# A change to a kernel

A Trainium2 kernel in raw Bass. Each change is traced through the code before it is run; then its result is given, and at the end why.

## The inputs

From the reference program:

~~~python
D_MODEL = 1024
BATCH = 1
SEQ = 256
DEPTH = 2
N_MIXERS = 2
N_POOL_LAYERS = (DEPTH + 1) // 2
N_GDN_LAYERS = DEPTH // 2
PLE_DIM = 256
D_FF = 4 * D_MODEL
POOL_WINDOWS = (2, 4, 8, 16)
N_POOL_GROUPS = len(POOL_WINDOWS)
POOL_GROUP = D_MODEL // N_POOL_GROUPS
GDN_HEADS = 8
GDN_HEAD_DIM = 128
GDN_KEY_DIM = GDN_HEADS * GDN_HEAD_DIM
GDN_VAL_DIM = GDN_HEADS * GDN_HEAD_DIM
GDN_CONV_DIM = 2 * GDN_KEY_DIM + GDN_VAL_DIM
GDN_IN_DIM = GDN_CONV_DIM + GDN_VAL_DIM + 2 * GDN_HEADS
CONV_WIDTH = 4
CHUNK = 64
DEEPNORM_ALPHA = (2.0 * DEPTH) ** 0.25
DEEPNORM_BETA = (8.0 * DEPTH) ** -0.25
LN_EPS = 1e-5
RMS_EPS = 1e-6
L2_EPS = 1e-6
DEPTH_2 = 1
HEAD_DIM = 64
N_NSA_HEADS = 8
N_NSA_KV = 2
NSA_GROUP = N_NSA_HEADS // N_NSA_KV
N_FOX_HEADS = 8
D_NSA = N_NSA_HEADS * HEAD_DIM
D_FOX = N_FOX_HEADS * HEAD_DIM
D_MIX = D_NSA + D_FOX
D_KV = N_NSA_KV * HEAD_DIM
D_PROJ = D_NSA + 6 * D_KV + 3 * N_NSA_HEADS + 3 * D_FOX + N_FOX_HEADS
CMP_BLOCK = 32
CMP_STRIDE = 16
TOP_K = 4
def setup_inputs(seed=0):
    out = dict(first_inputs(seed))
    for name, value in second_inputs(seed + 1).items():
        if name != "x":
            out[name + "_2"] = value
    return out
def setup_inputs(seed=0):
    import zlib
    import numpy as np
    out = dict(_drawn_inputs(seed))
    spreads = {}
    factors = {'gdn_norm_w': 4.139,
     'ple_gate_b': 6.258,
     'pe_cmp_k_2': 5.227,
     'b_router_2': 2.832,
     'b_up_2': 8.0,
     'b_down_2': 8.0,
     'ln_ple_2': 139.926,
     'ln_f_2': 22.457}
    for name, (base, spread) in spreads.items():
        noise = np.random.default_rng([zlib.crc32(name.encode()), seed]).standard_normal(out[name].shape)
        drawn = base * np.exp(spread * noise) if base else spread * noise
        out[name] = __import__('jax').numpy.asarray(drawn.astype(out[name].dtype))
    for name, factor in factors.items():
        out[name] = (out[name] * factor).astype(out[name].dtype)
    return out
~~~

## The kernel

This version passes the check below. Parts that the changes do not touch are left out, as marked.

~~~python
from contextlib import ExitStack
import numpy as np
import concourse.bass as bass
from concourse import mybir
F32 = mybir.dt.float32
F32R = mybir.dt.float32r
I32 = mybir.dt.int32
ALU = mybir.AluOpType
ACT = mybir.ActivationFunctionType
AX = mybir.AxisListType
P = 128
SEQ = 256
TILES = SEQ // P
D = 1024
KT = D // P
HEADS = 8
DFF = 4096
STEP = 512
# ... lines 19 to 32 left out
PASSES = 4
BIG = 1e30
# ... lines 35 to 46 stand in the diff
        "cmp_part_psum", "cmp_hid_psum", "fox_rows1_psum", "cmp_kv_psum", "fox_rows0_psum", "cmp_score_psum", "cmp_pT_psum", "cmp_o_psum", "router_psum",
        "router_rank_psum", "router_wT_psum", "router_ids_psum", "router_sorted_psum",
# ... lines 49 to 58 stand in the diff
        "cmp_part", "cmp_hv4", "att_kf", "cmp_kcc", "cmp_vblk", "fox_bias", "cmp_diff", "cmp_prob", "cmp_pT", "cmp_o",
        "router_top", "router_chosen", "router_rank", "router_weight", "router_perm", "router_wT", "router_ids",
        "router_sorted",
# ... lines 62 to 69 stand in the diff
def shape_tables():
    p = np.arange(P)[:, None]
    c = np.arange(P)[None, :]
    t = {}
    t["ident"] = (p == c)
# ... lines 75 to 94 left out
    bias = np.where(ok, -d, 0.0).reshape(P, 1, 2, 1, 16) * slopes.reshape(1, 2, 1, 4, 1)
    valid = np.broadcast_to(ok.reshape(P, 1, 2, 1, 16), bias.shape)
    t["cmp_bias"] = np.where(valid, bias, -BIG).reshape(P, -1)
# ... lines 98 to 131 left out
    at, where = 0, {}
# ... lines 133 to 160 left out
    for n, (c0, cn) in enumerate(ATT_COLS):
# ... lines 162 to 230 left out
def build(nc, places, tokens, weights, experts, rows, expert_b, b_down, ple_in, small, tables, bands, parts, heads_rows, out):
    with ExitStack() as ctx:
# ... lines 233 to 235 left out
        def sem(name):
            if name not in sems:
                sems[name] = ctx.enter_context(nc.semaphore(name))
            return sems[name]
# ... lines 240 to 258 left out
        ps = ctx.enter_context(nc.psum_tensor("ps", [P, 4, 1024], F32))
# ... lines 260 to 265 left out
        ident, ones, upto = table("ident"), table("ones"), table("upto")
# ... lines 267 to 275 left out
        def view(flat, shape):
            if len(shape) == 1:
                return flat
            names = "abcd"[:len(shape)]
            return flat.rearrange(f"p ({' '.join(names)}) -> p {' '.join(names)}", **{n: s for n, s in zip(names, shape)})
# ... lines 281 to 287 left out
        def fill(sp, name, slot, after=None, count=0, width=UNIT):
# ... lines 289 to 314 left out
        def flag_up(name):
            e = next(e for e in FLAGS if name in FLAGS[e])
            assert FLAGS[e][flags_up[e]] == name, (name, FLAGS[e][flags_up[e]])
            flags_up[e] += 1
            return sem(f"{e}_flags")
        def flag(name):
            e = next(e for e in FLAGS if name in FLAGS[e])
            return sem(f"{e}_flags"), FLAGS[e].index(name) + 1
        chained = {"v": 0, "a": 0}
        def link(eng, ins, which="v"):
            chained[which] += 1
            ins.then_inc(sem("chain_" + which), 1)
            eng.wait_ge(sem("chain_" + which), chained[which])
        V, A, G, T = nc.vector, nc.scalar, nc.gpsimd, nc.tensor
# ... lines 329 to 346 left out
            sp.dma_start(tab[:, later_at:eps_at], tables[:, later_at:eps_at]).then_inc(sem("small_loaded"), 16)
            sp.dma_start(par[:], small).then_inc(sem("small_loaded"), 16)
# ... lines 349 to 355 left out
        def v_layer_norm(v, tag, produce, gain, bias, meanwhile=None):
# ... lines 357 to 374 left out
            v.sem_inc(sem("row_used"), 1 if bias in EARLY else 2)
        def a_layer_norm(a, tag, t):
            a.wait_ge(sem(f"norm_var{t}"), count(LAYER_NORMS, tag))
            A.activation(std[:, t:t + 1], mv[:, t, 1:2], ACT.Sqrt, bias=eps(EPS5)).then_inc(sem(f"norm_std{t}"), 1)
# ... lines 379 to 387 left out
        def a_rms_norm(a, tag, t, ready=None, least=0):
# ... lines 389 to 391 left out
            A.activation(std[:, t:t + 1], mv[:, t, 1:2], ACT.Sqrt, bias=eps(EPS6), scale=1.0 / D).then_inc(sem(f"norm_std{t}"), 1)
        def pe_keep_running(bank_, columns):
            for n in range(columns // 256):
                T.matmul(bank_[:, 0:256], ident, tab[:, 0:256], start=True, stop=True, skip_group_check=True)
        def pe_transpose(pe, t, src, ready, least, pair=None, idle=None):
# ... lines 397 to 522 left out
        MLP_CHUNKS, MLP_BUFFERS, MLP_SPLIT_SLOT = 8 * MLP_STEPS, 4, 4
        GDN_UNITS, GDN_FIRST = 8, MLP_CHUNKS
# ... lines 525 to 534 left out
        def sp_mlp(sp, layer):
            ups = weights[places["unit"][f"mlp{layer}_up0"]:places["unit"][f"mlp{layer}_up0"] + 2 * MLP_STEPS]
            ups = ups.rearrange("(i j m) p n -> i j m p n", j=2, m=2)
            with sp.Fori(0, MLP_STEPS // 2 - 1) as i:
                for j in range(2):
                    sp.wait_ge(sem("part_low"), CHUNKS_BEFORE[layer] + 16 * i + 8 * j + 4)
                    sp.dma_start(ring[:, 2 * j, :], ups[i + 1, j, 0]).then_inc(unit_full[2 * j], 16)
                    sp.wait_ge(sem("part_low"), CHUNKS_BEFORE[layer] + 16 * i + 8 * j + 12)
# ... lines 543 to 552 left out
        def pe_mlp(pe, layer):
            mlp_base[layer] = taken[:4]
            base = CHUNKS_BEFORE[layer]
            def weights_of(g, buffer):
                pe.wait_ge(sem("part_low"), base + g + 1)
# ... lines 558 to 614 left out
        def v_part_low(v, chunk, raw, buffer):
            v.wait_ge(sem("part_high"), chunk + 1)
            high, low = split_buffer(MLP_SPLIT_SLOT, buffer)
            V.tensor_tensor(low, raw, high, ALU.subtract).then_inc(sem("part_low"), 1)
# ... lines 619 to 658 left out
        def a_part_high(a, chunk, raw, buffer):
            if not isinstance(chunk, int) or chunk >= MLP_BUFFERS:
                a.wait_ge(sem("part_used"), chunk - MLP_BUFFERS + 1)
            A.copy(split_buffer(MLP_SPLIT_SLOT, buffer)[0], raw).then_inc(sem("part_high"), 1)
# ... lines 663 to 701 left out
        qkvT = scratch(0, 24, SEQ)
# ... lines 703 to 705 left out
        beta, g_in, g_log, g_abs, g_dec, gc, exp_gc, bg, g_ea = (
# ... lines 707 to 710 left out
        slot01 = ring[:, 0:2, :].rearrange("p a b -> p (a b)")
        slot23 = ring[:, 2:4, :].rearrange("p a b -> p (a b)")
        def heads16(flat):
            return flat.rearrange("p (h t c) -> p h t c", h=HEADS, t=TILES)
        LT, TI, TT, PR = (slot01[:, 2048 * n:2048 * (n + 1)] for n in range(4))
        spread_beta, spread_gate, spread_k, spread_q = LT, TI, TT, PR
        DEC, QKT, VB = (slot23[:, 2048 * n:2048 * (n + 1)] for n in range(3))
        LT, KBG, KD = slot23[:, 6144:8192], LT[:, 0:1024], LT[:, 1024:2048]
# ... lines 719 to 727 left out
        NEAR = 4
        def tile_of(flat, t):
            return heads16(flat)[:, :, t, :]
# ... lines 731 to 734 left out
        def half(flat, g):
            return flat[:, 1024 * g:1024 * (g + 1)]
# ... lines 737 to 742 left out
        def gdn_chunk(n, c):
            return GDN_FIRST + 4 * (n - 1) + c
        def gdn_raw(n, c):
            return ring[:, n % 4, c * CHUNK:(c + 1) * CHUNK]
        def pe_gdn_in(pe):
            def parts(n, c):
                pe.wait_ge(sem("part_low"), gdn_chunk(n, c) + 1)
# ... lines 750 to 762 left out
            pe.wait_ge(sem("small_loaded"), 32)
# ... lines 764 to 768 left out
            m.then_inc(flag_up("gdn_ba_psum"), 1)
            pe.wait_ge(sem("gdn_x_low"), TILES)
            for n in range(1, 6):
                if n == 3:
# ... lines 773 to 778 left out
                    m.then_inc(flag_up("gdn_rows_psum"), 1)
# ... lines 780 to 822 left out
        def sp_gdn_rows_out(sp):
            sp.wait_ge(sem("gdn_rows"), 2)
            sp.dma_start(heads_rows[0:2].rearrange("n (h c) -> h n c", h=HEADS), rowsT.rearrange("p n t c -> p n (t c)"))\
              .then_inc(sem("gdn_rows_kept"), 16)
        def sp_gdn_spread(sp, n, to, done="gdn_spread"):
            sp.dma_start(to, heads_rows[n:n + 1, :].to_broadcast((P, HEADS * SEQ))).then_inc(sem(done), 16)
        def sp_gdn_rows_in(sp):
            sp.wait_ge(sem("gdn_rows_kept"), 16)
            sp.wait_ge(sem("part_low"), gdn_chunk(4, 3) + 1)
            sp_gdn_spread(sp, 0, spread_gate)
            sp_gdn_spread(sp, 1, spread_beta)
        def sp_gdn_norms(sp):
            for i, n in enumerate((1, 0)):
                sp.wait_ge(sem("gdn_rnorm"), i + 1)
                for row_ in range(2):
                    to = heads_rows[2 + n, 4 * SEQ * row_:4 * SEQ * (row_ + 1)].rearrange("(j c) -> j c", j=4)
                    sp.dma_start(to, root[row_:row_ + 97:32, n, :]).then_inc(sem("gdn_rows_kept"), 16)
            sp.wait_ge(sem("part_low"), gdn_chunk(5, 3) + 1)
            sp.wait_ge(sem("gdn_rows_kept"), 16 + 4 * 16)
# ... lines 842 to 844 left out
        def a_gdn_in(a):
# ... lines 846 to 855 left out
            a.wait_ge(sem("small_loaded"), 32)
# ... lines 857 to 862 left out
            A.activation(g_log, g_abs, ACT.Ln, bias=eps(ONE)).then_inc(flag_up("gdn_log"), 1)
            def taps(n):
                if n == 0:
                    a.wait_ge(sem("gdn_in_psum"), 1)
                else:
                    a.wait_ge(sem("part_used"), gdn_chunk(n + 1, 0))
                for b in range(4):
                    m = A.activation(qkvT[:, 4 * n + b, :], ps[:, n % 4, b * SEQ:(b + 1) * SEQ], ACT.Copy,
                                     scale=conv_w[:, 4 * n + b, 3:4])
                m.then_inc(sem("gdn_tap"), 1)
            def silu(n):
                a.wait_ge(sem("gdn_conv"), n + 1)
                A.activation(qkvT[:, 4 * n:4 * n + 4, :], qkvT[:, 4 * n:4 * n + 4, :], ACT.Silu).then_inc(sem("gdn_qkv"), 1)
            def roots():
                for i, n in enumerate((1, 0)):
                    a.wait_ge(sem("gdn_sum_psum"), i + 1)
                    A.activation(root[:, n, :], ps[:, 0, 512 * n:512 * n + SEQ], ACT.Sqrt, bias=eps(EPS6 if n else EPS6_128),
                                 scale=1.0 if n else float(P)).then_inc(sem("gdn_root"), 1)
            for n in range(6):
# ... lines 882 to 886 left out
                if n == 2:
                    a.wait_ge(sem("gdn_rows"), 1)
                    A.activation(exp_gc, gc, ACT.Exp).then_inc(flag_up("gdn_exp_gc"), 1)
# ... lines 890 to 896 left out
            for half_ in (1, 0):
                a.wait_ge(sem("gdn_diff"), 2 - half_)
                A.activation(half(DEC, half_), half(DEC, half_), ACT.Exp).then_inc(sem("gdn_exp"), 1)
            a.wait_ge(sem("part_used"), gdn_chunk(GDN_UNITS, 0))
            A.activation(z_silu, ps[:, 2:4, :], ACT.Silu).then_inc(flag_up("gdn_z"), 1)
        def v_gdn_in(v):
# ... lines 903 to 911 left out
            v.wait_ge(sem("small_loaded"), 32)
            link(v, V.tensor_scalar(neg_upto, upto, -1.0, BIG, ALU.add, ALU.mult))
            v.wait_ge(*flag("gdn_ba_psum"))
# ... lines 915 to 924 left out
            for n in range(6):
# ... lines 926 to 935 left out
                if n == 1:
                    v.wait_ge(*flag("gdn_rows_psum"))
# ... lines 938 to 945 left out
            V.tensor_tensor(bg, beta, exp_gc, ALU.mult).then_inc(flag_up("gdn_bg"), 1)
        def pe_gdn_inverse(pe):
            def far(t, name, lhs, rhs):
                for h in range(HEADS):
                    out_ = ps[:, 2 + t, h * P:(h + 1) * P]
                    if rhs is None:
                        m = T.transpose(out_, lhs[:, h, t * P:(t + 1) * P], ident)
                    else:
                        m = T.matmul(out_, lhs[:, h, t * P:(t + 1) * P], rhs[:, h, t * P:(t + 1) * P], start=True, stop=True)
                m.then_inc(flag_up(f"gdn_{name}{t}_psum"), 1)
# ... lines 956 to 969 left out
            def T_products(l):
                for t in range(TILES):
                    pe.wait_ge(*flag(f"gdn_TT{l - 1}_{t}"))
                    pe.wait_ge(*flag(f"gdn_P{l}_{t}"))
                    near_product(l, "T", t, near_TT, near_P)
            pe.wait_ge(sem("gdn_conv"), 6)
            pe.wait_ge(sem("gdn_root"), 2)
            pe.wait_ge(sem("gdn_unit"), 2)
            for t in range(TILES):
# ... lines 979 to 982 left out
                                     skip_group_check=True)
# ... lines 984 to 1010 stand in the diff
                    for j in (0, 2):
                        m = T.matmul(near_psum(0, t)[quarters[j + 1], 32 * h:32 * h + 32],
# ... lines 1013 to 1020 stand in the diff
                for h in range(HEADS):
                    at = slice(32 * h, 32 * h + 32)
                    T.matmul(near_psum(1, t)[quarters[1], at], near_TT[quarters[1], t, at], near_P[quarters[1], t, at],
                             start=True, stop=True, skip_group_check=True)
                    for j in (0, 2):
# ... lines 1026 to 1033 stand in the diff
                    at = slice(64 * h, 64 * h + 64)
                    m = T.matmul(ps[high, 0, 512 * t + 64 * h:512 * t + 64 * h + 64], system(LT, h, t)[low, high], mid_T[low, t, at],
                                 start=True, stop=True, skip_group_check=True)
                m.then_inc(flag_up(f"gdn_P6_{t}_psum"), 1)
            pe.wait_ge(*flag("gdn_diag_low"))
# ... lines 1039 to 1046 left out
        def a_gdn_inverse(a):
            def copy_P(l):
                for t in range(TILES):
                    a.wait_ge(*flag(f"gdn_P{l}_{t}_psum"))
                    A.copy(near_P[:, t, :], near_psum(0, t)).then_inc(flag_up(f"gdn_P{l}_{t}"), 1)
            def scaled_v(t):
                a.wait_ge(*flag(f"gdn_v{t}_psum"))
                for h in range(HEADS):
# ... lines 1055 to 1076 stand in the diff
                    m = A.copy(heads16(TT)[rows_, :, :, rows_].rearrange("p h t c -> p t h c"),
                               near_TT[rows_, :, :].rearrange("p t (h c) -> p t h c", h=HEADS))
                m.then_inc(flag_up(f"gdn_diag_{name}"), 1)
        def v_gdn_inverse(v):
            v.wait_ge(sem("gdn_spread"), 32)
            for half_ in (1, 0):
                for h in range(4 * half_, 4 * half_ + 4):
                    for t in range(TILES):
                        m = V.scalar_tensor_tensor(out=system(DEC, h, t), in0=system(spread_gate, h, t), scalar=gc[:, h, t:t + 1],
# ... lines 1086 to 1089 left out
            for half_ in (1, 0):
                blocks = qkvT[:, 8 + 4 * half_:12 + 4 * half_, :].rearrange("p a b -> p (a b)")
                V.tensor_tensor(blocks, blocks, half(spread_k, half_), ALU.mult).then_inc(sem("gdn_unit"), 1)
            v.wait_ge(sem("gdn_exp"), 2)
            by_tile = lambda flat, j: heads16(flat)[32 * j:32 * j + 32, :, :, 32 * j:32 * j + 32].rearrange("p h t c -> p t h c")
            for j in range(4):
                m = V.tensor_tensor(near[32 * j:32 * j + 32, :, :].rearrange("p t (h c) -> p t h c", h=HEADS), by_tile(DEC, j),
                                    by_tile(spread_beta, j), ALU.mult)
            m.then_inc(flag_up("gdn_near_decay"), 1)
            masks = [repeat(table(f"level{l}"), HEADS) for l in range(5)]
            ones32 = repeat(eye32, HEADS)
# ... lines 1101 to 1108 stand in the diff
                v.wait_ge(*flag(f"gdn_QK{t}_psum"))
                V.tensor_tensor(tile_of(QKT, t), tile_of(DEC, t), heads8(ps[:, 2 + t, :]), ALU.mult)                 .then_inc(flag_up(f"gdn_QKT{t}"), 1)
# ... lines 1111 to 1114 left out
            for t in range(TILES):
                v.wait_ge(*flag(f"gdn_near{t}"))
                masked(0, t)
# ... lines 1118 to 1120 left out
            for t in range(TILES):
# ... lines 1122 to 1127 stand in the diff
                    v.wait_ge(*flag(f"gdn_T{l}_{t}_psum"))
                    V.tensor_tensor(near_T[:, t, :], near_T[:, t, :], near_psum(1, t), ALU.subtract).then_inc(flag_up(f"gdn_T{l}_{t}"), 1)
# ... lines 1130 to 1145 stand in the diff
            for t in range(TILES):
                negated(tile_of(TT, t)[0:32, :, 32:64], slice(0, 32), t, 32)
                negated(tile_of(TT, t)[64:96, :, 96:128], slice(64, 96), t, 32).then_inc(flag_up(f"gdn_TT5_{t}"), 1)
# ... lines 1149 to 1151 left out
            for t in range(TILES):
                v.wait_ge(*flag(f"gdn_T6_{t}_psum"))
                negated(tile_of(TT, t)[0:64, :, 64:128], slice(0, 64), t, 64).then_inc(flag_up(f"gdn_TT6_{t}"), 1)
            whole_QK(1)
# ... lines 1156 to 1178 stand in the diff
            pe.wait_ge(*flag("gdn_diag_high"))
# ... lines 1180 to 1184 left out
            for h in range(HEADS):
                m = T.matmul(head(ps[:, 1, :], h), head(KBG, h), system(TT, h, 1), start=True, stop=True)
            m.then_inc(flag_up("gdn_wT_psum"), 1)
            pe.wait_ge(*flag("gdn_u0"))
# ... lines 1189 to 1196 left out
            pe.wait_ge(*flag("gdn_state"))
# ... lines 1198 to 1202 left out
            for h in range(HEADS):
                m = T.matmul(head(ps[:, 1, :], h), qkvT[:, h, P:SEQ], head(STATE, h), start=True, stop=True)
            m.then_inc(flag_up("gdn_os_psum"), 1)
            pe.wait_ge(*flag("gdn_vnew"))
# ... lines 1207 to 1209 left out
        def a_gdn_out(a):
            a_load_table(a, ACT.Sqrt)
            a.wait_ge(*flag("gdn_u0_psum"))
            A.copy(U0, ps[:, 0, :]).then_inc(flag_up("gdn_u0"), 1)
            a.wait_ge(*flag("gdn_state_psum"))
            A.copy(STATE, ps[:, 2, :]).then_inc(flag_up("gdn_state"), 1)
            def root(t):
                a.wait_ge(sem("gdn_o_sum"), t + 1)
                part = rms16[:, HEADS * t:HEADS * (t + 1)]
                A.activation(part, part, ACT.Sqrt, bias=eps(EPS6), scale=1.0 / P).then_inc(sem("gdn_o_root"), 1)
# ... lines 1220 to 1223 left out
            A.copy(VNEW, ps[:, 3, :]).then_inc(flag_up("gdn_vnew"), 1)
# ... lines 1225 to 1228 left out
        def v_gdn_out(v):
# ... lines 1230 to 1234 left out
            def square_sum(t):
                v.wait_ge(sem("gdn_o_square"), t + 1)
                V.tensor_reduce(rms16[:, HEADS * t:HEADS * (t + 1)], pre[:, t, :].rearrange("p (h c) -> p h c", c=P), AX.X, ALU.add)\
                 .then_inc(sem("gdn_o_sum"), 1)
            def normed(t):
                v.wait_ge(sem("gdn_o_root"), t + 1)
                part = rms16[:, HEADS * t:HEADS * (t + 1)]
                link(v, V.reciprocal(part, part))
                o = O[:, t, :].rearrange("p (h c) -> p h c", c=P)
                link(v, V.tensor_tensor(o, o, spread(part, P), ALU.mult))
                V.tensor_tensor(pre[:, t, :], O[:, t, :], z_silu[:, t, :], ALU.mult).then_inc(sem("gdn_y"), 1)
            square_sum(0)
            v.wait_ge(sem("gdn_zw"), 1)
# ... lines 1248 to 1254 left out
        def pool_router(pool):
            pool.wait_ge(sem("small_loaded"), 32)
            w = view(param("w_router"), (KT, EXPERTS))
            G.tensor_tensor(w, w, spread(param("ln2"), EXPERTS), ALU.mult).then_inc(sem("router_scaled"), 1)
        def pool_gdn_z(pool):
            pool.wait_ge(*flag("gdn_z"))
            pool.wait_ge(sem("small_loaded"), 32)
            z16 = z_silu.rearrange("p t (h c) -> p (t h) c", c=P)
            G.tensor_tensor(z16, z16, repeat(param("norm_w"), 16), ALU.mult).then_inc(sem("gdn_zw"), 1)
        def v_residual(v, done, pair, t):
# ... lines 1265 to 1267 left out
        SEL, WIN, FOX = range(3)
        HD = 64
        COLS = P + SEQ
        projT = scratch(0, 16, SEQ)
        qnT, kvcT, ksT, kwT, qfT, kfT = projT[:, 0:4], projT[:, 4:6], projT[:, 6], projT[:, 7], projT[:, 8:12], projT[:, 12:16]
        nat = scratch(4096, TILES, 288)
# ... lines 1274 to 1280 stand in the diff
        pc32 = view(slot01[:, 6656:7168], (16, 32))
        pcT = view(slot01[:, 7168:7680], (4, P))
        m_small = side[:, 1, 0:512]
        raw_c = view(m_small[:, 0:256], (16, 16))
        cmp_part = view(m_small[:, 0:256], (2, P))
# ... lines 1286 to 1292 stand in the diff
        f_cum = view(m_small[:, 472:488], (HEADS, TILES))
# ... lines 1294 to 1298 left out
        STEPS = [(b, r) for b in (SEL, WIN, FOX) for r in range(4)]
        def pe_att_in(pe):
# ... lines 1301 to 1304 left out
            def plain(out_, t, w, width, c0, cn):
                for k in range(KT):
                    m = T.matmul(out_, xT[:, k, t * P:(t + 1) * P], w[:, k * width + c0:k * width + c0 + cn],
# ... lines 1308 to 1357 left out
        def v_att_in(v):
            link(v, V.memset(cum_all, 0.0))
            V.memset(hv4, 0.0)
            V.memset(m_small[:, 272:352], 0.0).then_inc(flag_up("cmp_clear"), 1)
# ... lines 1362 to 1392 left out
        def a_att_in(a):
# ... lines 1394 to 1400 left out
            A.activation(f_log, f_abs, ACT.Ln, bias=eps(ONE)).then_inc(flag_up("fox_log"), 1)
# ... lines 1402 to 1484 left out
        def a_compress_exp(a):
            a.wait_ge(*flag("cmp_diff"))
            A.activation(raw_c, raw_c, ACT.Exp).then_inc(flag_up("cmp_exp"), 1)
        def v_compress(v):
# ... lines 1489 to 1497 left out
            bias, mask = view(table("cmp_bias"), (16, 16)), view(table("cmp_mask"), (16, 16))
# ... lines 1499 to 1519 left out
        def head_of(branch, r, half_):
            return 2 * r + half_ if branch == FOX else 4 * half_ + r
        def pe_attention(pe):
            def scores(n):
                branch, r = STEPS[n]
                if n == 0:
                    pe.wait_ge(*flag("fox_bias"))
                if n >= 2:
                    pe.wait_ge(sem("att_raw"), n - 1)
                for half_ in range(2):
                    rows_ = slice(HD * half_, HD * half_ + HD)
                    q = (qfT if branch == FOX else qnT)[rows_, r, :]
                    k = {SEL: ksT, WIN: kwT, FOX: kfT[:, r, :]}[branch][rows_, :]
                    out_ = ps[:, n % 2, 512 * half_:512 * half_ + COLS]
                    T.matmul(out_[:, 0:P], q[:, 0:P], k[:, 0:P], start=True, stop=True)
# ... lines 1535 to 1542 stand in the diff
                else:
                    pe.wait_ge(*flag("att_vf"))
# ... lines 1545 to 1551 stand in the diff
                pe.wait_ge(sem("att_probT"), n + 1)
                if r == 0:
                    if branch == SEL:
                        pe.wait_ge(*flag("cmp_o"))
                    else:
                        pe.wait_ge(sem("att_o"), branch)
                for half_ in range(2):
                    h = head_of(branch, r, half_)
                    def val(t):
                        return vf[:, t, HD * h:HD * h + HD] if branch == FOX else \
                            nat[:, t, 128 * branch + HD * half_:128 * branch + HD * half_ + HD]
                    o0, o1 = ps[:, 3, HD * h:HD * h + HD], ps[:, 3, 512 + HD * h:512 + HD * h + HD]
                    T.matmul(o0, probT[:, n % 2, 3 * half_, :], val(0), start=True, stop=True)
                    T.matmul(o1, probT[:, n % 2, 3 * half_ + 1, :], val(0), start=True, stop=False)
                    m = T.matmul(o1, probT[:, n % 2, 3 * half_ + 2, :], val(1), start=False, stop=True)
                m.then_inc(sem("att_value_psum"), 1)
            pe_compress_turn(pe)
            scores(0)
# ... lines 1570 to 1587 stand in the diff
                    else:
                        m = V.scalar_tensor_tensor(out=raw, in0=src, scalar=HD ** -0.5 * 2.0 ** (h + 1),
# ... lines 1590 to 1603 stand in the diff
            v.wait_ge(sem("att_prob"), 4 * b + 4)
            v.wait_ge(sem("att_o"), b + 1)
# ... lines 1606 to 1614 left out
            if b != SEL:
                v.sem_inc(sem("att_mix"), 1)
        def a_attention(a):
            def turn(n):
                a.wait_ge(sem("att_probT_psum"), n + 1)
                if n >= 2:
                    a.wait_ge(sem("att_value_psum"), n - 1)
                A.copy(probT[:, n % 2], view(ps[:, 2, 0:768], (6, P))).then_inc(sem("att_probT"), 1)
            def out_of(branch):
# ... lines 1624 to 1641 stand in the diff
            v.wait_ge(*flag("att_rms"))
            link(v, V.reciprocal(att4b, att4))
            g = row(v, "gn")
            for t in range(TILES):
                for q in range(2):
                    part = mix[:, t, 512 * q:512 * q + 512]
                    m = V.scalar_tensor_tensor(out=part, in0=part, scalar=att4b[:, 2 * t + q:2 * t + q + 1],
# ... lines 1649 to 1652 left out
        def a_att_mix(a):
# ... lines 1654 to 1659 left out
            A.activation(att4, att4, ACT.Sqrt, bias=eps(EPS6), scale=1.0 / 512).then_inc(flag_up("att_rms"), 1)
# ... lines 1661 to 1783 left out
        def a_router(a):
            a.wait_ge(*flag("router_top"))
            for t in range(TILES):
                A.activation(weight[:, t, :], logit[:, t, :], ACT.Exp, bias=neg_top[:, t:t + 1]).then_inc(sem("router_exp"), 1)
# ... lines 1788 to 1911 left out
        def pe_experts(pe, n):
            cnt, later = counter(n), later_counter(n)
            def chunk(k, r):
                q = r if isinstance(k, int) and k == 0 else FIRST + r
                turn = 0 if isinstance(k, int) and k == 0 else k - 1
                pe.wait_ge(unit_full[q % RING], 16 * (taken[q % RING] + EXPERTS * n + turn + q // RING + 1))
# ... lines 1918 to 1924 left out
            def bias(first_bank, pick, start=True):
# ... lines 1926 to 2018 left out
            def turn(g, u, which, blocks=4):
                pe.wait_ge(sem("moe_act"), cnt(5, g, u + 1))
                for c in range(blocks):
                    ins = T.transpose(bank(6)[:, c * P:(c + 1) * P], act[:, which, c * P:(c + 1) * P], ident)
                ins.then_inc(sem("moe_turned"), 1)
# ... lines 2024 to 2366 left out
        def v_experts(v, n):
# ... lines 2368 to 2409 left out
            def add(k, banks, pieces=range(4)):
                v.wait_ge(sem("moe_added"), sums_before(n, k))
                for i in pieces:
                    t, half_ = i // 2, i % 2
                    part = x[:, t, half_ * STEP:(half_ + 1) * STEP]
# ... lines 2415 to 2417 left out
            def add_bias(banks):
                for i in range(4):
                    t, half_ = i // 2, i % 2
                    part = x[:, t, half_ * STEP:(half_ + 1) * STEP]
# ... lines 2422 to 2452 left out
            def tail():
# ... lines 2454 to 2463 left out
                def gate_part(t, half_):
                    part = gate[t][:, half_ * STEP:(half_ + 1) * STEP]
                    v.wait_ge(sem("gate_part_psum"), 2 * t + half_ + 1)
                    v.wait_ge(sem("gate_added"), GATE_ADDED[(t, half_)] - 1)
                    if t == 0:
                        V.tensor_copy(part, bank(GATE_BANK)).then_inc(sem("gate_added"), 1)
                    else:
                        V.tensor_tensor(part, part, bank(GATE_BANK), ALU.add).then_inc(sem("gate_added"), 1)
                def gate_sum(i, expert, pieces=range(4)):
                    v.wait_ge(sem("gate_added"), GATE_ADDED[expert] - 4)
                    for n_ in pieces:
                        t, half_ = n_ // 2, n_ % 2
                        part = gate[t][:, half_ * STEP:(half_ + 1) * STEP]
                        by = weight_s[:, t, expert:expert + 1]
                        v.wait_ge(sem("gate_sum"), 4 * (i - 1) + n_ + 1)
                        if i == 1 and t == 1:
                            V.tensor_scalar(part, bank(banks[n_]), by, None, ALU.mult).then_inc(sem("gate_added"), 1)
# ... lines 2481 to 2483 left out
                def y_turned(i):
                    v.wait_ge(sem("gate_y_turned"), i)
                    blocks = bank(6).rearrange("p (c h r s) -> p h c r s", c=4, h=2, r=2)
# ... lines 2487 to 2643 left out
        def a_experts(a, n):
# ... lines 2645 to 2657 left out
            def sigmoid(g, u, which, width=STEP):
                a.wait_ge(sem("moe_gate"), cnt(5, g, u + 1))
                A.activation(act[:, which, 0:width], gate_c[:, 0:width], ACT.Sigmoid, scale=1.702).then_inc(sem("moe_sigmoid"), 1)
            def keep_turned(g, u, which, blocks=4):
                a.wait_ge(sem("moe_turned"), cnt(5, g, u + 1))
                A.copy(actT[:, which, 0:blocks], view(bank(6)[:, 0:blocks * P], (blocks, P))).then_inc(sem("moe_actT"), 1)
# ... lines 2664 to 2769 left out
        def a_gate_std(a, t, n):
# ... lines 2771 to 2773 left out
            A.activation(std[:, t:t + 1], mv[:, t, 1:2], ACT.Sqrt, bias=eps(EPS6), scale=1.0 / D).then_inc(sem("gate_std"), 1)
# ... lines 2775 to 2815 left out
        def v_final(v):
            v.wait_ge(sem("last_row_loaded"), 16)
            g = side[:, 0, :]
            for t in range(TILES):
                for half_ in range(2):
                    part = slice(512 * half_, 512 * half_ + 512)
                    v.wait_ge(sem("ple_gate"), 2 * TILES + 2 * t + half_ + 1)
                    V.tensor_tensor(ple2[:, t, part], ple2[:, t, part], gate[t][:, part], ALU.mult).then_inc(sem("ple_side"), 1)
                    v.wait_ge(sem("ple_side"), 2 * TILES + 2 * t + half_ + 1)
                    V.tensor_tensor(x[:, t, part], x[:, t, part], ple2[:, t, part], ALU.add).then_inc(sem("last_x"), 1)
            for t in range(TILES):
                v_rms_norm(v, "rnf", g, t)
        def a_final(a):
            a_load_table(a, ACT.Sigmoid)
            for t in range(TILES):
                a.wait_ge(sem("gate_rstd"), t + 1)
                for half_ in range(2):
                    part = slice(512 * half_, 512 * half_ + 512)
# ... lines 2834 to 2886 left out
        def _(pool):
            before_z = places["row"]["gate_b1"] + 1
# ... lines 2889 to 2896 stand in the diff
            pe_pool(pe)
# ... lines 2898 to 3031 left out
~~~

## The check

Each version is built for the chip and then run in the instruction-level simulator with its race detector on. The run must end, and the outputs must be finite and agree with the reference within bounds. A version can fail by a data race, a semaphore race, a deadlock, NaN or inf, wrong values, a read of memory that it has not written, or a refusal by the build. The simulator fills memory that was never written with NaN and refuses most reads of bytes that still belong to an earlier tile.

## Change 1, to the kernel above

~~~diff
--- before.py
+++ after.py
@@ -35,12 +35,12 @@
 LIMIT = 7.0
 FLAGS = {
     "tensor": (
-        "gdn_ba_psum", "gdn_rows_psum", "gdn_near0_psum", "gdn_near1_psum", "gdn_KK0_psum", "gdn_KK1_psum",
-        "gdn_P1_0_psum", "gdn_P1_1_psum", "gdn_v0_psum", "gdn_T1_0_psum", "gdn_T1_1_psum", "gdn_v1_psum",
-        "gdn_P2_0_psum", "gdn_P2_1_psum", "gdn_T2_0_psum", "gdn_T2_1_psum", "gdn_k0_psum",
-        "gdn_P3_0_psum", "gdn_P3_1_psum", "gdn_T3_0_psum", "gdn_T3_1_psum", "gdn_k1_psum",
-        "gdn_P4_0_psum", "gdn_P4_1_psum", "gdn_QK0_psum", "gdn_T4_0_psum", "gdn_T4_1_psum",
-        "gdn_P5_0_psum", "gdn_P5_1_psum", "gdn_QK1_psum", "gdn_T5_0_psum", "gdn_T5_1_psum",
+        "gdn_ba_psum", "gdn_rows_psum", "gdn_near0_psum", "gdn_near1_psum", "gdn_KK0_psum",
+        "gdn_P1_0_psum", "gdn_P1_1_psum", "gdn_v1_psum", "gdn_T1_0_psum", "gdn_T1_1_psum", "gdn_v0_psum",
+        "gdn_P2_0_psum", "gdn_P2_1_psum", "gdn_k1_psum", "gdn_T2_0_psum", "gdn_T2_1_psum", "gdn_k0_psum",
+        "gdn_P3_0_psum", "gdn_P3_1_psum", "gdn_KK1_psum", "gdn_T3_0_psum", "gdn_T3_1_psum", "gdn_QK0_psum",
+        "gdn_P4_0_psum", "gdn_P4_1_psum", "gdn_QK1_psum", "gdn_T4_0_psum", "gdn_T4_1_psum",
+        "gdn_P5_0_psum", "gdn_P5_1_psum", "gdn_T5_0_psum", "gdn_T5_1_psum",
         "gdn_P6_0_psum", "gdn_P6_1_psum", "gdn_T6_0_psum", "gdn_T6_1_psum",
         "gdn_u0_psum", "gdn_wT_psum", "gdn_state_psum", "gdn_o0_psum", "gdn_vnew_psum", "gdn_os_psum",
         "gdn_o1_psum", "att_kv_psum", "att_nat_psum", "att_qf_psum", "fox_cum_psum",
@@ -49,10 +49,10 @@
     ),
     "vector": (
         "gdn_ba", "gdn_g_in", "gdn_g", "gdn_bg", "gdn_near_decay", "gdn_near0", "gdn_near1", "gdn_M0_0", "gdn_M0_1",
-        "gdn_TT0_0", "gdn_TT0_1", "gdn_T0_0", "gdn_M1_0", "gdn_T0_1", "gdn_M1_1", "gdn_LT0",
-        "gdn_T1_0", "gdn_T1_1", "gdn_TT1_0", "gdn_TT1_1", "gdn_M2_0", "gdn_M2_1", "gdn_LT1",
-        "gdn_T2_0", "gdn_T2_1", "gdn_TT2_0", "gdn_TT2_1", "gdn_M3_0", "gdn_M3_1",
-        "gdn_T3_0", "gdn_T3_1", "gdn_TT3_0", "gdn_TT3_1", "gdn_M4_0", "gdn_M4_1",
+        "gdn_TT0_0", "gdn_TT0_1", "gdn_T0_0", "gdn_M1_0", "gdn_T0_1", "gdn_M1_1", "gdn_M2_0", "gdn_M2_1", "gdn_DB0", "gdn_LT0",
+        "gdn_T1_0", "gdn_T1_1", "gdn_TT1_0", "gdn_TT1_1", "gdn_DB1", "gdn_M3_0", "gdn_M3_1",
+        "gdn_T2_0", "gdn_T2_1", "gdn_TT2_0", "gdn_TT2_1", "gdn_q0", "gdn_q1", "gdn_M4_0", "gdn_M4_1",
+        "gdn_T3_0", "gdn_T3_1", "gdn_TT3_0", "gdn_TT3_1", "gdn_LT1",
         "gdn_T4_0", "gdn_T4_1", "gdn_TT4_0", "gdn_TT4_1", "gdn_QKT0",
         "gdn_T5_0", "gdn_T5_1", "gdn_TT5_0", "gdn_TT5_1", "gdn_P6_0", "gdn_P6_1", "gdn_TT6_0", "gdn_TT6_1", "gdn_QKT1",
         "gdn_wT", "cmp_clear", "att_kv", "att_nat", "cmp_in", "fox_f", "fox_lf",
@@ -62,8 +62,8 @@
     ),
     "scalar": (
         "gdn_beta", "gdn_log", "gdn_exp_gc", "gdn_z",
-        "gdn_P1_0", "gdn_P1_1", "gdn_VB0", "gdn_P2_0", "gdn_P2_1", "gdn_VB1", "gdn_P3_0", "gdn_P3_1", "gdn_KD",
-        "gdn_P4_0", "gdn_P4_1", "gdn_KBG", "gdn_P5_0", "gdn_P5_1", "gdn_diag_low", "gdn_diag_high", "gdn_u0", "gdn_state", "gdn_vnew",
+        "gdn_P1_0", "gdn_P1_1", "gdn_VB1", "gdn_P2_0", "gdn_P2_1", "gdn_VB0", "gdn_KBG", "gdn_P3_0", "gdn_P3_1", "gdn_KD",
+        "gdn_P4_0", "gdn_P4_1", "gdn_P5_0", "gdn_P5_1", "gdn_diag_low", "gdn_diag_high", "gdn_u0", "gdn_state", "gdn_vnew",
         "att_qn", "att_gates", "fox_log", "att_qf", "cmp_exp", "att_vf", "att_rms",
     ),
 }
@@ -984,27 +984,30 @@
                 m.then_inc(flag_up(f"gdn_near{t}_psum"), 1)
             pe.wait_ge(*flag("gdn_z"))
             far(0, "KK", k, k)
-            far(1, "KK", k, k)
             P_products(1)
             pe.wait_ge(sem("gdn_qkv"), 6)
+            far(1, "v", v, None)
+            T_products(1)
             pe.wait_ge(*flag("gdn_LT0"))
             far(0, "v", v, None)
-            T_products(1)
-            pe.wait_ge(*flag("gdn_LT1"))
-            far(1, "v", v, None)
             P_products(2)
+            pe.wait_ge(*flag("gdn_VB1"))
+            far(1, "k", k, None)
             T_products(2)
             pe.wait_ge(*flag("gdn_VB0"))
             far(0, "k", k, None)
             P_products(3)
+            pe.wait_ge(*flag("gdn_KBG"))
+            far(1, "KK", k, k)
             T_products(3)
-            pe.wait_ge(*flag("gdn_VB1"))
-            far(1, "k", k, None)
+            pe.wait_ge(*flag("gdn_KD"))
+            pe.wait_ge(*flag("gdn_q1"))
+            far(0, "QK", k, q)
             P_products(4)
-            pe.wait_ge(sem("gdn_unit"), 3)
-            pe.wait_ge(*flag("gdn_KD"))
-            far(0, "QK", k, q)
+            pe.wait_ge(*flag("gdn_LT1"))
+            far(1, "QK", k, q)
             T_products(4)
+            pe_keep_running(ps[:, 0, 256:512], 512)
             for t in range(TILES):
                 pe.wait_ge(*flag(f"gdn_T4_{t}"))
                 for h in range(HEADS):
@@ -1013,8 +1016,7 @@
                                      system(LT, h, t)[quarters[j], 32 * j + 32:32 * j + 64],
                                      near_T[quarters[j], t, 32 * h:32 * h + 32], start=True, stop=True, skip_group_check=True)
                 m.then_inc(flag_up(f"gdn_P5_{t}_psum"), 1)
-            pe.wait_ge(*flag("gdn_KBG"))
-            far(1, "QK", k, q)
+            pe_keep_running(ps[:, 1, 256:512], 256)
             for t in range(TILES):
                 pe.wait_ge(*flag(f"gdn_TT4_{t}"))
                 pe.wait_ge(*flag(f"gdn_P5_{t}"))
@@ -1026,8 +1028,9 @@
                         m = T.matmul(near_psum(1, t)[quarters[j], at], near_P[quarters[j + 1], t, at],
                                      near_TT[quarters[j + 1], t, at], start=True, stop=True, skip_group_check=True)
                 m.then_inc(flag_up(f"gdn_T5_{t}_psum"), 1)
+            pe_keep_running(ps[:, 0, 256:512], 512)
             low, high = slice(0, 64), slice(64, 128)
-            pe.wait_ge(sem("gdn_pool"), 5)
+            pe.wait_ge(sem("gdn_pool"), 4)
             for t in range(TILES):
                 pe.wait_ge(*flag(f"gdn_T5_{t}"))
                 for h in range(HEADS):
@@ -1055,22 +1058,23 @@
                     m = A.activation(system(VB, h, t), ps[:, 2 + t, h * P:(h + 1) * P], ACT.Copy, scale=beta[:, h, t:t + 1])
                 m.then_inc(flag_up(f"gdn_VB{t}"), 1)
             copy_P(1)
+            scaled_v(1)
+            copy_P(2)
             scaled_v(0)
-            copy_P(2)
-            scaled_v(1)
+            a.wait_ge(*flag("gdn_k1_psum"))
+            a.wait_ge(*flag("gdn_DB1"))
+            for h in range(HEADS):
+                m = A.activation(KBG[:, h * P:(h + 1) * P], ps[:, 3, h * P:(h + 1) * P], ACT.Copy, scale=bg[:, h, 1:2])
+            m.then_inc(flag_up("gdn_KBG"), 1)
             copy_P(3)
             a.wait_ge(*flag("gdn_k0_psum"))
             for h in range(HEADS):
                 m = A.activation(KD[:, h * P:(h + 1) * P], ps[:, 2, h * P:(h + 1) * P], ACT.Copy, scale=system(DEC, h, 0)[:, P - 1:P])
             m.then_inc(flag_up("gdn_KD"), 1)
             copy_P(4)
-            a.wait_ge(*flag("gdn_k1_psum"))
-            for h in range(HEADS):
-                m = A.activation(KBG[:, h * P:(h + 1) * P], ps[:, 3, h * P:(h + 1) * P], ACT.Copy, scale=bg[:, h, 1:2])
-            m.then_inc(flag_up("gdn_KBG"), 1)
             copy_P(5)
             a.wait_ge(*flag("gdn_TT4_1"))
-            a.wait_ge(sem("gdn_pool"), 3)
+            a.wait_ge(sem("gdn_pool"), 2)
             for name, blocks in (("low", (2, 3)), ("high", (0, 1))):
                 for j in blocks:
                     rows_ = slice(32 * j, 32 * j + 32)
@@ -1101,8 +1105,13 @@
             def masked(l, t):
                 out_ = near_P[:, t, :] if l == 0 else near_M[:, l - 1, t, :]
                 V.tensor_tensor(heads8(out_), heads8(near[:, t, :]), masks[l], ALU.mult).then_inc(flag_up(f"gdn_M{l}_{t}"), 1)
+            def decay_beta(t):
+                V.tensor_tensor(tile_of(LT, t), tile_of(DEC, t), tile_of(spread_beta, t), ALU.mult).then_inc(flag_up(f"gdn_DB{t}"), 1)
+            def unit_q(half_):
+                blocks = qkvT[:, 4 * half_:4 * half_ + 4, :].rearrange("p a b -> p (a b)")
+                V.tensor_tensor(blocks, blocks, half(spread_q, half_), ALU.mult).then_inc(flag_up(f"gdn_q{half_}"), 1)
             def whole_L(t):
-                v.wait_ge(sem("gdn_pool"), 2)
+                v.wait_ge(*flag(f"gdn_DB{t}"))
                 v.wait_ge(*flag(f"gdn_KK{t}_psum"))
                 V.tensor_tensor(tile_of(LT, t), tile_of(LT, t), heads8(ps[:, 2 + t, :]), ALU.mult).then_inc(flag_up(f"gdn_LT{t}"), 1)
             def whole_QK(t):
@@ -1122,6 +1131,9 @@
                 v.wait_ge(*flag(f"gdn_TT0_{t}"))
                 V.transpose(near_T[:, t, :], near_TT[:, t, :]).then_inc(flag_up(f"gdn_T0_{t}"), 1)
                 masked(1, t)
+            masked(2, 0)
+            masked(2, 1)
+            decay_beta(0)
             whole_L(0)
             for l in range(1, NEAR + 1):
                 for t in range(TILES):
@@ -1130,16 +1142,22 @@
                 for t in range(TILES):
                     v.wait_ge(*flag(f"gdn_T{l}_{t}"))
                     V.transpose(near_TT[:, t, :], near_T[:, t, :]).then_inc(flag_up(f"gdn_TT{l}_{t}"), 1)
-                if l < NEAR:
-                    masked(l + 1, 0)
-                    masked(l + 1, 1)
                 if l == 1:
+                    decay_beta(1)
+                if l == 2:
+                    v.wait_ge(sem("gdn_rows_kept"), 16 + 5 * 16)
+                    unit_q(0)
+                    unit_q(1)
+                if l < NEAR - 1:
+                    masked(l + 2, 0)
+                    masked(l + 2, 1)
+                if l == 3:
                     whole_L(1)
             whole_QK(0)
             def negated(to, rows_, t, cols):
                 return V.tensor_scalar(to, ps[rows_, 1, 512 * t:512 * t + HEADS * cols].rearrange("p (h c) -> p h c", h=HEADS),
                                        -1.0, None, ALU.mult)
-            v.wait_ge(sem("gdn_pool"), 3)
+            v.wait_ge(sem("gdn_pool"), 2)
             for t in range(TILES):
                 v.wait_ge(*flag(f"gdn_T5_{t}_psum"))
                 negated(heads8(mid_T[32:64, t, :])[:, :, 0:32], slice(32, 64), t, 32).then_inc(flag_up(f"gdn_T5_{t}"), 1)
@@ -1156,23 +1174,15 @@
         def pool_gdn_inverse(pool):
             pool.wait_ge(sem("gdn_root"), 2)
             G.memset(mid_T[0:32, :, :], 0.0).then_inc(sem("gdn_pool"), 1)
-            pool.wait_ge(sem("gdn_spread"), 32)
-            pool.wait_ge(sem("gdn_exp"), 2)
-            pool.wait_ge(sem("part_low"), gdn_chunk(GDN_UNITS - 1, 3) + 1)
-            G.tensor_tensor(LT, DEC, spread_beta, ALU.mult).then_inc(sem("gdn_pool"), 1)
-            pool.wait_ge(sem("gdn_unit"), 2)
+            pool.wait_ge(*flag("gdn_M2_1"))
             G.memset(TT, 0.0).then_inc(sem("gdn_pool"), 1)
-            pool.wait_ge(sem("gdn_rows_kept"), 16 + 5 * 16)
-            q = qkvT[:, 0:8, :].rearrange("p a b -> p (a b)")
-            G.tensor_tensor(q, q, spread_q, ALU.mult).then_inc(sem("gdn_unit"), 1)
         def pool_gdn_middle(pool):
             pool.wait_ge(*flag("gdn_T4_1"))
-            pool.wait_ge(sem("gdn_zw"), 1)
             for j in range(2):
                 rows_ = slice(32 * j, 32 * j + 32)
                 to = mid_T[rows_, :, :].rearrange("p t (h c) -> p t h c", h=HEADS)[:, :, :, rows_]
                 from_ = near_T[rows_, :, :].rearrange("p t (h c) -> p t h c", h=HEADS)
-                pool.wait_ge(sem("gdn_pool"), 3 + j)
+                pool.wait_ge(sem("gdn_pool"), 2 + j)
                 G.tensor_copy(to, from_).then_inc(sem("gdn_pool"), 1)
         def pe_gdn_out(pe):
             head = lambda flat, h: flat[:, h * P:(h + 1) * P]
@@ -1274,7 +1284,8 @@
         vf = scratch(4672, TILES, 512)
         cmp_in = scratch(5696, 32, 32)
         fox_bias = scratch(6656, HEADS, COLS)
-        prob = view(slot01[:, 0:1536], (2, 2, COLS))
+        PROBS = 3
+        prob = view(slot23[:, 0:768 * PROBS], (PROBS, 2, COLS))
         probT = view(slot01[:, 1536:3072], (2, 6, P))
         o_att = view(slot01[:, 3072:6144], (3, TILES, 512))
         v_blk = view(slot01[:, 6144:6656], (2, 4, HD))
@@ -1286,7 +1297,7 @@
         c16 = m_small[:, 256:272]
         hid = view(m_small[:, 272:336], (2, 2, 16))
         kcc = m_small[:, 336:352]
-        mx = view(m_small[:, 352:368], (2, 8))
+        mx = view(m_small[:, 488:512], (PROBS, 8))
         f_c, f_abs, f_log = (view(m_small[:, 368 + 16 * n:384 + 16 * n], (HEADS, TILES)) for n in range(3))
         sums = view(m_small[:, 416:464], (3, TILES, HEADS))
         att4, att4b = m_small[:, 464:468], m_small[:, 468:472]
@@ -1535,8 +1546,6 @@
                     m = T.matmul(out_[:, P:COLS], q[:, P:SEQ], k, start=True, stop=True)
                 m.then_inc(sem("att_score_psum"), 1)
             def turn(n):
-                pe.wait_ge(sem("att_raw"), n + 1)
-                pe_keep_running(ps[:, n % 2, 0:512], 512)
                 pe.wait_ge(sem("att_prob"), n + 1)
                 if n >= 1:
                     pe.wait_ge(sem("att_probT"), n)
@@ -1545,7 +1554,7 @@
                 for half_ in range(2):
                     for b in range(3):
                         at = (3 * half_ + b) * P
-                        m = T.transpose(ps[:, 2, at:at + P], prob[:, n % 2, half_, b * P:(b + 1) * P], ident)
+                        m = T.transpose(ps[:, 2, at:at + P], prob[:, n % PROBS, half_, b * P:(b + 1) * P], ident)
                 m.then_inc(sem("att_probT_psum"), 1)
             def values(n):
                 branch, r = STEPS[n]
@@ -1570,18 +1579,20 @@
             scores(1)
             pe_compress_out(pe)
             for n in range(len(STEPS)):
-                turn(n)
                 if n + 2 < len(STEPS):
                     scores(n + 2)
-                values(n)
+                turn(n)
+                if n >= 1:
+                    values(n - 1)
+            values(len(STEPS) - 1)
         def v_attention(v):
             for n, (branch, r) in enumerate(STEPS):
                 v.wait_ge(sem("att_score_psum"), n + 1)
-                if n >= 2:
-                    v.wait_ge(sem("att_probT_psum"), n - 1)
+                if n >= PROBS:
+                    v.wait_ge(sem("att_probT_psum"), n - PROBS + 1)
                 for half_ in range(2):
                     h = head_of(branch, r, half_)
-                    raw, src = prob[:, n % 2, half_, :], ps[:, n % 2, 512 * half_:512 * half_ + COLS]
+                    raw, src = prob[:, n % PROBS, half_, :], ps[:, n % 2, 512 * half_:512 * half_ + COLS]
                     if branch == FOX:
                         m = V.scalar_tensor_tensor(out=raw, in0=src, scalar=HD ** -0.5, in1=fox_bias[:, h, :],
                                                    op0=ALU.mult, op1=ALU.subtract)
@@ -1590,14 +1601,14 @@
                                                    in1=table("neg_dist"), op0=ALU.mult, op1=ALU.add)
                 m.then_inc(sem("att_raw"), 1)
                 v.wait_ge(sem("att_raw"), n + 1)
-                top = view(mx[:, n % 2, 0:4], (2, TILES))
-                V.tensor_reduce(top[:, :, 0:1], prob[:, n % 2, :, 0:P], AX.X, ALU.max, negate=True)
-                link(v, V.tensor_reduce(top[:, :, 1:2], prob[:, n % 2, :, P:COLS], AX.X, ALU.max, negate=True))
+                top = view(mx[:, n % PROBS, 0:4], (2, TILES))
+                V.tensor_reduce(top[:, :, 0:1], prob[:, n % PROBS, :, 0:P], AX.X, ALU.max, negate=True)
+                link(v, V.tensor_reduce(top[:, :, 1:2], prob[:, n % PROBS, :, P:COLS], AX.X, ALU.max, negate=True))
                 scale = ones[:, 0:4] if branch == FOX else table("slopes")[:, 4 * r:4 * r + 4]
-                V.tensor_tensor(mx[:, n % 2, 4:8], mx[:, n % 2, 0:4], scale, ALU.mult).then_inc(sem("att_top"), 1)
+                V.tensor_tensor(mx[:, n % PROBS, 4:8], mx[:, n % PROBS, 0:4], scale, ALU.mult).then_inc(sem("att_top"), 1)
                 if n == 0:
                     v_compress_out(v)
-                if r == 2 and branch > SEL:
+                if r == 3 and branch > SEL:
                     v_att_branch(v, branch - 1)
             v_att_branch(v, FOX)
         def v_att_branch(v, b):
@@ -1624,18 +1635,20 @@
                 a.wait_ge(sem("att_value_psum"), 4 * branch + 4)
                 A.copy(o_att[:, branch], view(ps[:, 3, :], (TILES, 512))).then_inc(sem("att_o"), 1)
             for n, (branch, r) in enumerate(STEPS):
-                if r == 1 and branch > SEL:
-                    out_of(branch - 1)
                 a.wait_ge(sem("att_top"), n + 1)
                 for half_ in range(2):
                     h = head_of(branch, r, half_)
                     for t, (c0, c1) in enumerate(((0, P), (P, COLS))):
-                        m = A.activation(prob[:, n % 2, half_, c0:c1], prob[:, n % 2, half_, c0:c1], ACT.Exp,
-                                         bias=mx[:, n % 2, 4 + 2 * half_ + t:5 + 2 * half_ + t],
+                        part = prob[:, n % PROBS, half_, c0:c1]
+                        m = A.activation(part, part, ACT.Exp, bias=mx[:, n % PROBS, 4 + 2 * half_ + t:5 + 2 * half_ + t],
                                          scale=1.0 if branch == FOX else 2.0 ** -(h + 1),
                                          accum_out=sums[:, branch, t, h:h + 1])
                 m.then_inc(sem("att_prob"), 1)
-                turn(n)
+                if r == 1 and branch > SEL:
+                    out_of(branch - 1)
+                if n >= 1:
+                    turn(n - 1)
+            turn(len(STEPS) - 1)
             a_load_table(a, ACT.Sqrt)
             out_of(FOX)
         def v_att_mix(v):
@@ -2889,8 +2902,8 @@
             pool_rows(pool, 0, before_z)
             pool_router(pool)
             pool_gdn_inverse(pool)
+            pool_gdn_middle(pool)
             pool_gdn_z(pool)
-            pool_gdn_middle(pool)
             pool_rows(pool, before_z, places["row"]["ln_f"])
         @block.tensor
         def _(pe):
~~~

### Trace

1. The hunks in order.
- FLAGS tensor, vector, scalar: reordered; new vector names `gdn_DB0/1`, `gdn_q0/1`.
- `pe_gdn_inverse`: the `far` calls on banks `ps[:, 2]`, `ps[:, 3]` are reordered; three `pe_keep_running` calls on `ps[:, 0/1, 256:512]`; `gdn_pool` wait 5→4.
- `a_gdn_inverse`: `scaled_v(1)` first, KBG before KD with a wait on `gdn_DB1`; `gdn_pool` 3→2.
- `v_gdn_inverse`: new `decay_beta`, `unit_q`; `masked(l)` a level earlier; `whole_L(1)` at l=3; `gdn_pool` 3→2.
- Pool: the LT product and the q product go; the TT memset waits on `gdn_M2_1`; the `gdn_zw` wait goes; `3 + j`→`2 + j`.
- Attention: `prob` moves to `slot23[:, 0:2304]` with three buffers; `mx` moves to `m_small[:, 488:512]`; PE, vector and scalar loops reordered.
- Pool block: `pool_gdn_middle` before `pool_gdn_z`.

2. Flag order, asserted by `flag_up`. Tensor code: near0,1, KK0, P1, v1, T1, v0, P2, k1, T2, k0, P3, KK1, T3, QK0, P4, QK1, T4, P5, T5, P6. The list matches. Vector code: M1_1, M2_0, M2_1, DB0, LT0; l=1: T1, TT1, DB1, M3 (1 < 3); l=2: T2, TT2, q0, q1, M4; l=3: T3, TT3, LT1; l=4: T4, TT4; QKT0. It matches. Scalar code: P1, VB1, P2, VB0, KBG, P3, KD, P4, P5. No assertion fires.

3. Bank `ps[:, 2]`: KK0 is read by `whole_L(0)`; v0 waits `gdn_LT0`; k0 waits `gdn_VB0`; QK0 waits `gdn_KD`. Bank `ps[:, 3]`: v1 follows `gdn_z`; k1 waits `gdn_VB1`; KK1 waits `gdn_KBG`; QK1 waits `gdn_LT1`. Each overwrite has a wait on the previous reader.

4. Does the GDN section cycle? PE before k1 needs VB1, which needs only v1_psum and P1. KK1 needs KBG, which needs k1_psum and DB1; DB1 follows TT1, which needs T1_psum, issued earlier. QK0 needs q1, after TT2, and KD, after `copy_P(3)` and k0_psum. QK1 needs LT1, after TT3 and KK1_psum. All producers come earlier; no cycle.

5. `gdn_pool` counts: memset mid_T 1, memset TT 2, copies 3 and 4. Waits 2, 2, `2 + j` and 4 fit. `pool_gdn_z` now comes later but needs only `gdn_z`; `gdn_zw` still rises.

6. Aliases. `KBG, KD` are the old `LT[:, 0:1024]`, `LT[:, 1024:2048]`, which is `spread_beta`. `decay_beta(t)` reads `spread_beta` across all heads, so both halves. KBG waits `gdn_DB1`, count above DB0; KD follows that wait on the same engine. TT is `spread_k`, read by the two `gdn_unit` products. The memset now waits `gdn_M2_1` instead of `gdn_unit` 2. M2_1 comes after `v.wait_ge(gdn_near{t})`, which descends from near_psum, which PE issues after `pe.wait_ge(sem("gdn_unit"), 2)`. The read is complete through that chain.

7. Waits removed with the pool LT product: `gdn_spread` 32 and `gdn_exp` 2 both stand earlier in `v_gdn_inverse`. `part_low` at `gdn_chunk(7, 3) + 1` guards `slot23[:, 6144:8192]`, in ring slot 3, the raw weights of unit 7. PE waits `gdn_z` before KK0 but `decay_beta(0)` precedes that wait; however `part_low` is raised by the vector engine itself in `v_part_low`, and M2_1 lies behind near_psum. PE consumed unit 7 via `pe.wait_ge(part_low, gdn_chunk(n, c) + 1)` before issuing the near matmuls, so the raw reads were complete. `whole_L` waits DB{t} for its own read of LT.

8. `unit_q` waits `gdn_rows_kept` 96 as the pool did. Its blocks are 4×256 = 1024 columns, matching `half(spread_q, half_)`. QK0 waits q1, which counts above q0.

9. `pe_keep_running(ps[:, 0, 256:512], 512)` writes 256 columns in the first 2 KiB bank of `ps[:, 0]`, twice. `near_psum(0, t)` holds 8×32 = 256 columns; `negated` reads `ps[rows_, 1, 512 * t:...]`, so tile 0 sits at columns 0:256 of that same bank. The Trainium skill, "PSUM — Partial Sum Buffer", states that two engines on one bank and quadrant collide even at disjoint columns. First call: it follows `T_products(4)`, which waited `gdn_P4_0/1`, so `copy_P(4)` has finished reading; the next reader waits P5_psum, later on PE.

10. Second call, `ps[:, 1, 256:512]`, after the P5 loop, which waited `gdn_T4_0/1`; the vector subtraction from `near_psum(1, t)` is complete. The next reader waits T5_psum. Ordered.

11. Third call, on `ps[:, 0, 256:512]`, after T5, which waited `gdn_P5_0/1`; `copy_P(5)` is done. Next readers wait P6_psum. P6 writes 512 columns, overwriting the filler with `start=True`; the definition of its read is left out. Filler in `ps[:, 1, 256:512]` is outside the 256 columns that `negated(..., 32)` reads. No accumulation group is open across the calls.

12. `prob` in `slot23[:, 0:2304]`, ring slot 2 (first bytes, formerly DEC and part of QKT). Is ring slot 2 in other use during attention? The attention weight slots, the fills for the output projection and other scratch are left out; the printed attention buffers are in `slot01` only. This is not decidable from the printed lines. The first vector write follows `att_score_psum` 1, after `pe_att_in` on PE. `mx` takes 24 columns, 488:512, after `f_cum` at 472:488; it is written before each read.

13. Attention PE order, n=0: scores(2) waits `att_raw` 1 (bank 0 read done); turn(0) waits `att_prob` 1. n=1: scores(3), turn(1) waits `att_probT` 1, values(0). Scalar: exp(0); exp(1), turn(0); so PE turn(1) is met after scalar turn(0). Vector n=3 waits `att_probT_psum` 1, freeing prob 0 and mx 0, since PE turn(0) waited exp(0).

14. Branch edge. PE values(4), at n=5, waits `att_o` 1 and `att_probT` 5. Scalar n=5: exp(5), `out_of(0)` needs `att_value_psum` 4; values(3) is issued at PE n=4 after turn(4), needing `att_probT` 4, given at scalar n=4. Then scalar turn(4) gives probT 5, PE turn(5) proceeds, values(4) runs. exp(5) needs vector n=5: scores(5) at PE n=3, `att_probT_psum` 3. Met. Vector `v_att_branch(0)` at n=7 waits `att_prob` 4, `att_o` 1; n=7 needs probT_psum 5. Met.

15. `probT[:, n % 2]`: scalar turn(n) waits `att_value_psum` n−1, so values(n−2) is done; values(n−2) is issued at PE n−1 needing probT n−1. Last trip: turn(11) waits value 10, values(11) follows, `out_of(FOX)` waits 12. No stall.

16. No certain fault appears in the printed lines. The riskiest new accesses are `prob` in ring slot 2, whose other users are left out, and the filler matmuls beside `near_psum`, closed by `pe.wait_ge(*flag(f"gdn_P5_{t}"))` and the P4 and T4 waits. The forecast is a pass, with a race as the residual risk.

Verdict before the run: it passes the check (chance of passing: 66 in 100).

### Result

The version failed with a data race.

~~~text
RaceCondition: Serialization hazard (Pool instruction with Q7 core 0 reading SBUF partitions 32-47 then Pool instruction with Q7 core 2 reading SBUF partitions 32-47): the earlier instruction is Pool instruction #18 and engine Pool is only synchronized with Pool instructions through #17 when the current instruction issues; two Q7 cores both reading, or both writing, the same 16 SBUF partitions at the same time can corrupt data and hang the Pool engine (seen on trn2 hardware). Make the Pool engine wait for the earlier instruction's completion before it issues the current one.
Earlier instruction:
I-4056 :  PL TensorCopy wait:S[gdn_pool]>=3 out=[dt.float32@xT_set+65568:[[2048, 32], [64, 16], [1, 32]]] in=[dt.float32@ring_set+788992:[[24576, 32], [1, 512]]]  update:S[gdn_pool]++1
Current instruction:
I-4059 :  PL TensorTensor wait:S[small_loaded]>=32 out=[dt.float32@arena_set+6144:[[9728, 128], [1, 2048]]] in=[dt.float32@arena_set+6144:[[9728, 128], [1, 2048]], dt.float32@par_set+112:[[904, 128], [0, 16], [1, 128]]] op=AluOpType.mult  update:S[gdn_zw]++1
~~~

## Trying a fix

The message says that Pool instruction #18, a TensorCopy, is not waited for before the TensorTensor that raises `gdn_zw`. The copy is `j = 1` in `pool_gdn_middle`: it waits `gdn_pool` 3 and reads `near_T` on partitions 32-63. Cores count from the operand's start partition, so core 0 takes 32-47 there, while in the 128-partition product of `pool_gdn_z` core 2 takes them. The change swapped the two calls and dropped the `gdn_zw` wait that ordered the old direction; nothing orders the new one. The memsets give counts 1 and 2, the copies 3 and 4, so `pool_gdn_z` has to wait for `gdn_pool` 4. The first copy already waits 2 and the second 3, so the first copy is ordered after the memsets and the second after the first.

~~~diff
--- before.py
+++ after.py
@@ -1269,4 +1269,5 @@
         def pool_gdn_z(pool):
             pool.wait_ge(*flag("gdn_z"))
+            pool.wait_ge(sem("gdn_pool"), 4)
             pool.wait_ge(sem("small_loaded"), 32)
             z16 = z_silu.rearrange("p t (h c) -> p (t h) c", c=P)
~~~

Count 4 comes only from the completed second copy, issued earlier on the same engine, so the product can no longer overlap it. The copies depend on `gdn_T4_1` and not on `gdn_zw`, so no cycle forms. The product is now the last of these Pool instructions, and a left-out Pool instruction with another start partition could meet it unwaited. `prob` in `slot23` and the moved `mx` may still hide a later race, which is the larger risk. Chance of passing: 72 in 100.

The patched version passed the check.

The pass confirms that waiting for the second copy closes the reported hazard and that no other fault fails the check; the patched version was not run on a chip. The patch cures the fault. It gives up the overlap of the product with the copies and keeps the change, swapped calls included. The printed code shows no further place to mend. The forecast's later Pool instruction with another start partition was a guess at left-out lines.

## Why change 1 failed

The rule that decides the case comes from the message: two Q7 cores must not both read, or both write, the same 16 partitions at once, even where the instructions share no tensor. Before the change `pool_gdn_z` ran first, and `pool.wait_ge(sem("gdn_zw"), 1)` held the copies until the product had completed.

The Trainium skill, "GPSIMD Engine Reference", says that consecutive Pool instructions are no barrier between cores. On trn2 such a meeting has been seen to corrupt data and hang the engine, as the message says; whether it happens depends on timing.

The trace in hindsight. Step 1 recorded that "the `gdn_zw` wait goes" and that the Pool calls were swapped. Step 5 then closed both with "`pool_gdn_z` now comes later but needs only `gdn_z`; `gdn_zw` still rises." It checked counts and liveness, and did not ask whether Pool neighbours on different tensors need a wait. Its "only" is also inexact, because `pool_gdn_z` waits on `small_loaded` as well.

The printed code gave a hint. `near_T` and `mid_T` show no data link to `z16`, so the removed `gdn_zw` wait was likely there to serialize Pool against Pool. The swap needed the mirror wait.

Step 7 claimed "`decay_beta(0)` precedes that wait", an order between two engines that no quoted line gives. Its statement that PE consumed unit 7 rests on lines that are left out. Step 9 placed tile 0 of `near_psum(0, t)` in the filler's bank from a line that reads `ps[:, 1]`, which is another bank; the definition of `near_psum` is left out. Step 11 says that P6 overwrites the filler, but P6 writes `ps[high, 0, ...]`, partitions 64 to 127 only, so the filler stays on the lower 64 partitions. Step 12's "in `slot01` only" does not hold as written, since `nat` and `vf` come from `scratch` and `raw_c` from `side`.

The patched version keeps the code of these steps. It also keeps the `prob` move and the filler matmuls that step 16 ranked riskiest, and it passed.

To carry over. When Pool routines are reordered, or a wait between two Pool instructions is removed, list each pair of Pool compute instructions that can now be in flight together, neighbours or not, with the partition ranges of what they read and of what they write. Where two ranges that are both read, or both written, overlap but give the same 16 partitions to different cores because they start at different partitions, look for a wait, direct or through other waits, that makes the earlier instruction complete before the later one issues, even if the tensors differ.
